# A change to a kernel

A Trainium2 kernel in raw Bass. Each change is traced through the code before it is run; then its result is given, and at the end why.

## The inputs

From the reference program:

~~~python
D_MODEL = 1024
BATCH = 1
SEQ = 256
DEPTH = 1
CTX_LEN = 256
GRID_W = 64
D_MIX = D_MODEL
RW_WIDTH = D_MIX // 2
RW_HEAD = 64
RW_HEADS = RW_WIDTH // RW_HEAD
DECAY_LORA = 64
AAA_LORA = 64
MLA_WIDTH = D_MIX - RW_WIDTH
MLA_HEADS = 8
QK_NOPE = 64
QK_ROPE = 32
QK_DIM = QK_NOPE + QK_ROPE
V_HEAD = MLA_WIDTH // MLA_HEADS
Q_LORA = 384
KV_LORA = 256
AXIS_DIM = QK_ROPE // 2
ROPE_THETA = 10000.0
Q_BLOCK = 128
NORM_EPS = 1e-6
LNX_EPS = 64e-5
ATTN_SCALE = QK_DIM ** -0.5
N_SHIFT = 3 * RW_WIDTH + 2 * DECAY_LORA + 2 * AAA_LORA
MLA_LAT = Q_LORA + KV_LORA + QK_ROPE
D_IN = N_SHIFT + RW_WIDTH + MLA_LAT + MLA_WIDTH
SPLITS = (N_SHIFT, N_SHIFT + RW_WIDTH, N_SHIFT + RW_WIDTH + MLA_LAT)
DEPTH_2 = 2
CHUNK = 64
SSM_WIDTH = D_MODEL // 4
SSM_GROUP = 16
SSM_GROUPS = SSM_WIDTH // SSM_GROUP
SSM_STATE = 64
GMLP_WIDTH = D_MODEL // 4
GMLP_HEADS = 4
GMLP_HEAD_DIM = GMLP_WIDTH // GMLP_HEADS
GMLP_WINDOW = 128
DIFF_WIDTH = D_MODEL // 2
DIFF_HEADS = 4
CONV_WIDTH = 3
def setup_inputs(seed=0):
    out = dict(first_inputs(seed))
    for name, value in second_inputs(seed + 1).items():
        if name != "x":
            out[name + "_2"] = value
    return out
def setup_inputs(seed=0):
    import zlib
    import numpy as np
    out = dict(_drawn_inputs(seed))
    spreads = {}
    factors = {'rw_w2': 8.0,
     'rw_a0': 7.277,
     'rw_kk': 5.737,
     'rw_ka': 6.059,
     'rw_lnx_g': 4.962,
     'rw_lnx_b': 8.0,
     'mla_q_norm_g': 8.0,
     'mla_kv_norm_g': 8.0,
     'mla_w_uq': 2.908,
     'ssm_a_re_2': 64.0,
     'ssm_a_im_2': 29.216,
     'ssm_log_dt_2': 29.504,
     'ssm_b_re_2': 40.856,
     'ssm_b_im_2': 43.128,
     'ssm_c_re_2': 40.608,
     'ssm_c_im_2': 41.2,
     'ssm_b_glu_2': 43.393,
     'gmlp_v_g_2': 5.746,
     'gmlp_b_s_2': 5.228,
     'q_norm_g_2': 4.509,
     'k_norm_g_2': 4.938,
     'subln_g_2': 4.937,
     'ffn_norm_g_2': 3.231,
     'conv_b_2': 3.173}
    for name, (base, spread) in spreads.items():
        noise = np.random.default_rng([zlib.crc32(name.encode()), seed]).standard_normal(out[name].shape)
        drawn = base * np.exp(spread * noise) if base else spread * noise
        out[name] = jnp.asarray(drawn.astype(out[name].dtype))
    for name, factor in factors.items():
        out[name] = (out[name] * factor).astype(out[name].dtype)
    return out
~~~

## The kernel

This version passes the check below. Parts that the changes do not touch are left out, as marked.

~~~python
from contextlib import ExitStack
from itertools import count as count_from
import math
import numpy as np
import concourse.bass as bass
from concourse import mybir
ALU = mybir.AluOpType
ACT = mybir.ActivationFunctionType
F32 = mybir.dt.float32
U8 = mybir.dt.uint8
AX_X = mybir.AxisListType.X
MUL, ADD, SUB, MAX, POW = ALU.mult, ALU.add, ALU.subtract, ALU.max, ALU.pow
P = 128
D = 1024
SEQ = 256
KD = D // P
RW, HEAD, HEADS = 512, 64, 8
RB = RW // P
N_SHIFT = 3 * RW + 256
Q_LORA, KV_LORA, ROPE = 384, 256, 32
QK = 96
ATTN_SCALE = QK ** -0.5
LNX_EPS = 64e-5
EPS = 1e-6
DECAY = math.exp(-0.5)
DEPTH = 2
SSM, GROUPS, STATE = 256, 16, 64
ST = GROUPS * STATE // P
D_FF = 2816
FB = D_FF // P
PAIRS = 2
UP_TILES = FB // PAIRS
DOWN_K = 4
DOWN_TILES = -(-FB // DOWN_K)
RING_1, RING_2 = 3, 4
SLOT = KD * 512
TWO_PI = 2.0 * math.pi
TWO_PI_DOWN = 6.2831845
ROUND = 1.5 * 2.0 ** 23
PI_PARTS = (6.28125, 0.0019350051879882812, TWO_PI - 6.28125 - 0.0019350051879882812)
GELU_C = math.sqrt(2.0 / math.pi)
# ... lines 42 to 47 left out
    at = 0
# ... lines 49 to 52 left out
CONST = {}
at = 0
# ... lines 55 to 60 left out
N_CONST = at
def shape_constants():
    c = np.zeros((P, N_CONST), np.float32)
    i = np.arange(P)
    def put(name, a):
        c[:a.shape[0], CONST[name]:CONST[name] + a.shape[1]] = a
# ... lines 67 to 85 left out
    put("time", np.tile(np.arange(256, dtype=np.float32), (P, 1)))
# ... lines 87 to 95 left out
    late = np.zeros((1, 256), np.float32)
# ... lines 97 to 103 left out
    tiles = []
    def add(name, src, k, cols):
        s = src.rearrange("(k p) n -> p k n", p=P)
        half = (k + 1) // 2
        tiles.append((name, [((0, half * cols), (half, cols), s[:, 0:half, :]), ((half * cols, k * cols), (k - half, cols), s[:, half:k, :])]))
    def add_ada(n):
        add(("ada", n), w["ada_w"][0, :, 512 * n:512 * n + 512], KD, 512)
# ... lines 111 to 138 left out
PROJ = [[("w", 0, 0, 128, 512), ("a", 0, 128, 128, 512), ("g", 0, 256, 128, 256), ("g", 1, 384, 128, 256)],
# ... lines 140 to 145 left out
MU_BLOCK = {"r": 0, "k": 4, "v": 8, "w": 12, "a": 13}
SHIFTED = [(k, i) for tile in PROJ for k, i, *_ in tile if k in MU_BLOCK]
GATES = [(k, i) for tile in PROJ for k, i, *_ in tile if k in ("g", "gm")]
LATENTS = [(k, i) for tile in PROJ for k, i, *_ in tile if k in ("cq", "ckv", "kr")]
US = {key: n + 1 for n, key in enumerate(SHIFTED)}
ORDER = ((2, 3, 0, 1), (3, 2, 1, 0))
LEVELS = 6
SEMAPHORES = """angle_raw a_bar_sc act_T angle b_spread bk_ch bonus_in c0 c_masked c_silu c_tanh consts crow d_bias d_hat d_rstd d_var
 d_w decays derived dt_exp e_made g_tanh gelu_in gelu_tanh h0 hp_pads k_tok kk_rn kk_sq kkf lam_exp lam_sum
 levels lora lw_in m_bias m_prob mix_gmlp mix_rw mix_ssm mod_cols out_done p2_load pads params_1 params_2 q2
 q_tok qk_rot qk_rstd qk_var rotated rotated_used rstd_1 rstd_a rstd_f rstd_lat s_in s_out scanned sine ssq ssq_a
 ssq_f tables u_theta us var_1 var_a var_f vec_step vg_n vg_rstd vg_var weights_used x1 x_in xs xs_a y_cubic
 y_gelu y_hat y_rstd y_tanh y_var""".split()
def build(nc, w, consts, levels, out):
    tiles = weight_tiles(w)
# ... lines 161 to 170 left out
    with ExitStack() as ctx:
        def sb(name, shape, dt=F32):
            return ctx.enter_context(nc.sbuf_tensor(name, shape, dt))
# ... lines 174 to 180 left out
        small = sb("small", [P, 512])
        NW = 30600
        work = sb("work", [P, NW])
        def take_work(at, *shape):
            n = int(np.prod(shape))
            assert at + n <= NW, (at, n)
            v = work[:, at:at + n]
            if len(shape) > 1:
                names = "abcd"[:len(shape)]
                v = v.rearrange(f"p ({' '.join(names)}) -> p {' '.join(names)}", **{k: m for k, m in zip(names, shape)})
            return v
        def C(name, n=P, rows=P):
            return con[0:rows, CONST[name]:CONST[name] + n]
        def col(name, n=1, i=0):
            a = COLS_1[name] + i
            return prm[:, a:a + n]
        bank = [ctx.enter_context(nc.psum_tensor(f"bank{b}", [P, 512], F32)) for b in range(8)]
        S = {n: ctx.enter_context(nc.semaphore(n)) for n in SEMAPHORES}
        bank_full = [ctx.enter_context(nc.semaphore(f"bank_full{b}")) for b in range(8)]
        bank_free = [ctx.enter_context(nc.semaphore(f"bank_free{b}")) for b in range(8)]
        slot_full = [ctx.enter_context(nc.semaphore(f"slot_full{s}")) for s in range(RING_2)]
        turns = {"short": 0, "long": 0}
        place = {}
        def turn(key, pool="short"):
            first, n = (0, 6) if pool == "short" else (6, 2)
            b, use = first + turns[pool] % n, turns[pool] // n
            turns[pool] += 1
            assert key not in place, key
            place[key] = (b, use + 1)
            return bank_free[b], use
        def bank_of(key):
            return bank[place[key][0]]
        def filling(key):
            return bank_full[place[key][0]], 1
        def when_full(key):
            return bank_full[place[key][0]], place[key][1]
        def emptying(key):
            return bank_free[place[key][0]], 1
        def when_empty(key):
            return bank_free[place[key][0]], place[key][1]
        vec_steps = count_from(1)
        def slot(n):
            s = slot_of[n]
            return ring[:, s * SLOT:(s + 1) * SLOT] if s < RING_1 else work[:, NW - (RING_2 - s) * SLOT:NW - (RING_2 - s - 1) * SLOT]
# ... lines 225 to 266 left out
        QM, AK = take_work(A0 + 5120, 2, 8, P), take_work(A0 + 7168, 2, 8, P)
        RBm, RKm = take_work(A0 + 9216, 2, 8, P), take_work(A0 + 11264, 2, 8, P)
        NT = take_work(A0 + 13312, 2, 2, 4, P)
        TM, XM = take_work(A0 + 15360, 2, 4, P), take_work(A0 + 16384, 2, 4, P)
# ... lines 271 to 283 left out
        M0 = 2576
# ... lines 285 to 288 left out
        v2 = take_work(M0 + 5632, 2, 512)
# ... lines 290 to 294 left out
        G0 = M0 + 16640
        m1, m2, xr = take_work(G0, 512), take_work(G0 + 512, 512), take_work(G0 + 1024, 512)
        gs = take_work(G0 + 1536, 2, 512)
        pr1, pr2 = take_work(G0 + 2560, 2, 512), take_work(G0 + 3584, 2, 512)
        qT2, kT2 = xnT[:, 0:4, :], xnT[:, 4:8, :]
        H0 = G0 + 4608
        prob2, wT2 = take_work(H0, 2, 512), take_work(H0 + 1024, 2, 512)
        o2 = qkr[:, 0]
        junk2, bexp = take_work(H0, D), take_work(H0 + 1024, 2, 2, 4, 32)
        tabs = take_work(H0 + 1536, 2, 2, 2, 64)
        xs2 = take_work(G0 + 2048, 2, D)
        rot = take_work(G0 + 1536, 2, 8, 64)
        ang = take_work(G0, ST, SEQ)
# ... lines 308 to 312 left out
        def shift_dest(key):
            kind, i = key
            return {"w": usw, "a": usa}[kind] if kind in "wa" else {"k": kb, "v": vb, "r": rb}[kind][:, i, :]
# ... lines 316 to 318 left out
        def k2(l, name, n=1, i=0):
            base = (COLS_2A["all"] + COLS_2B["all"]) * l
            if name in COLS_2A:
                return prm2[:, base + COLS_2A[name] + i:base + COLS_2A[name] + i + n]
            base += COLS_2A["all"]
            return prm2[:, base + COLS_2B[name] + i:base + COLS_2B[name] + i + n]
# ... lines 325 to 327 left out
        def _(pe):
# ... lines 329 to 331 left out
            def weights(name, *shape):
                n = index[name]
                assert n == used[0], (name, n, used[0])
                used[0] += 1
                pe.wait_ge(slot_full[slot_of[n]], 32 * fills[n])
                v = slot(n)[:, 0:int(np.prod(shape))]
                return v.rearrange("p (k n) -> p k n", k=shape[0])
            def weights_done(key=None, ins=None):
                if ins is not None:
                    ins.then_inc(S["weights_used"], 1)
                    partly[0] += 1
                released.append((bank_full[place[key][0]], place[key][1]) if ins is None else (S["weights_used"], partly[0]))
# ... lines 344 to 346 left out
            b = bank_of("ccol")
            tr(b[:, 0:16], crow[0:16, :], ident[0:16, 0:16]).then_inc(*filling("ccol"))
            pe.wait_ge(*when_empty("ccol"))
            cc = small[:, 0:16].rearrange("p (j k) -> p k j", j=2)
            def modulation_rows(n):
                wt = weights(("ada", n), KD, 512)
                pe.wait_ge(*turn(("mod_row", n)))
                b = bank_of(("mod_row", n))
                for k in range(KD):
                    ins = mm(b[0:2, :], cc[:, k, :], wt[:, k, :], start=(k == 0), stop=(k == KD - 1))
                ins.then_inc(*filling(("mod_row", n)))
                weights_done(("mod_row", n))
            def modulation_columns(key, rows, ns):
                for n in ns:
                    pe.wait_ge(*when_empty(("mod_row", n)))
                pe.wait_ge(*turn(key))
                b = bank_of(key)
                for m in range(4 * len(ns)):
                    ins = tr(b[:, 2 * m:2 * m + 2], rows[0:2, P * m:P * m + P], ident[0:2, 0:2])
                ins.then_inc(*filling(key))
# ... lines 367 to 370 left out
            b = bank_of("prm")
            tr(b[:, 0:COLS_1["all"]], prow[0:COLS_1["all"], :], ident[0:COLS_1["all"], 0:COLS_1["all"]]).then_inc(*filling("prm"))
            pe.wait_ge(S["params_2"], 16 * 24)
            pe.wait_ge(*turn("prm2"))
# ... lines 375 to 479 left out
            N = 2 * HEADS
# ... lines 481 to 512 left out
            def decays_and_rates(i, d):
                c, n, lo = ORDER[d][i], 2 * i + d, 64 * d
                for key, wl, src in (("lw", 0, usw), ("la", 1, usa)):
                    pe.wait_ge(*turn((key, n)))
                    b = bank_of((key, n))
                    for k in range(RB):
                        ins = mm(b[:, P * k:P * k + P], lora[lo:lo + 64, wl, P * k:P * k + P], src[lo:lo + 64, P * c:P * c + P],
                                 start=True, stop=True)
                    ins.then_inc(*filling((key, n)))
# ... lines 522 to 539 left out
                    def gram(key, left, right):
                        pe.wait_ge(*turn(key))
                        b = bank_of(key)
                        lo = 64 * key[2]
                        for j in range(4):
                            ins = mm(b[:, P * j:P * j + P], left[lo:lo + 64, j, :], right[lo:lo + 64, j, :], start=True, stop=True)
                        ins.then_inc(*filling(key))
# ... lines 547 to 668 left out
            def project_out(l, name, tag):
                for j in range(2):
                    wt = weights((name, j) if l is None else (name, l, j), KD, 512)
                    for t in range(2):
                        pe.wait_ge(*turn((tag, l, j, t)))
                        b = bank_of((tag, l, j, t))
                        for k in range(KD):
                            ins = mm(b[:, :], mixT[:, k, P * t:P * t + P], wt[:, k, :], start=(k == 0), stop=(k == KD - 1))
                        ins.then_inc(*filling((tag, l, j, t)))
                    weights_done((tag, l, j, 1))
# ... lines 679 to 684 left out
            for l in range(DEPTH):
                def to_channels(key, norm):
                    pe.wait_ge(S["xs_a"], 2 * norm + 2)
                    for j in range(4):
                        pe.wait_ge(*turn((key, l, j)))
                        b = bank_of((key, l, j))
                        for i in range(2):
                            for t in range(2):
                                ins = tr(b[:, (2 * i + t) * P:(2 * i + t + 1) * P], xs2[:, t, P * (2 * j + i):P * (2 * j + i) + P], ident)
                        ins.then_inc(*filling((key, l, j)))
                    for j in range(4):
                        pe.wait_ge(*when_empty((key, l, j)))
# ... lines 697 to 705 left out
                def token_rows(n, cols, t):
                    if t == 0:
                        wt_now[0] = weights(("in2", l, n), KD, cols)
                    pe.wait_ge(*turn(("tok", l, n, t)))
                    b = bank_of(("tok", l, n, t))
                    for k in range(KD):
                        ins = mm(b[:, 0:cols], xnT[:, k, P * t:P * t + P], wt_now[0][:, k, :], start=(k == 0), stop=(k == KD - 1))
                    ins.then_inc(*filling(("tok", l, n, t)))
                    if t == 1:
                        weights_done(("tok", l, n, 1))
# ... lines 716 to 743 left out
                pe.wait_ge(*when_empty(("cT", l)))
                pe.wait_ge(*turn(("ssm_y", l), "long"))
                y = bank_of(("ssm_y", l))
                for s in range(ST + 2):
# ... lines 748 to 793 left out
                        ins.then_inc(*filling(("qkT", l, c, j)))
                for c in range(2):
                    for j in range(2):
                        pe.wait_ge(*when_empty(("qkT", l, c, j)))
                for t in range(2):
                    pe.wait_ge(*when_empty(("tok", l, 4, t)))
                for i in range(8 + 2):
                    if i < 8:
                        t, h = i // 4, i % 4
                        keys = P * (t + 1)
                        for c in range(2):
                            lo = 64 * c
                            pe.wait_ge(*turn(("ds", l, i, c)))
                            b = bank_of(("ds", l, i, c))
                            mm(b[:, 0:keys], qT2[lo:lo + 64, h, P * t:P * t + P], kT2[lo:lo + 64, h, 0:keys], start=True, stop=False)
                            ins = mm(b[:, keys - P:keys], C("late", 128, 1), C("late", 256, 1)[:, 128:256], start=False, stop=True)
                            ins.then_inc(*filling(("ds", l, i, c)))
                    if 1 <= i <= 8:
                        n = i - 1
                        pe.wait_ge(S["d_w"], 8 * l + n + 1)
                        pe.wait_ge(*turn(("dwT", l, n)))
                        b = bank_of(("dwT", l, n))
                        for k in range(n // 4 + 1):
                            ins = tr(b[:, P * k:P * k + P], prob2[:, n % 2, P * k:P * k + P], ident)
                        ins.then_inc(*filling(("dwT", l, n)))
                    if i >= 2:
                        n = i - 2
                        t, h = n // 4, n % 4
                        pe.wait_ge(*when_empty(("dwT", l, n)))
                        if h == 0:
                            pe.wait_ge(*turn(("do", l, t), "long"))
                            b_o = bank_of(("do", l, t))
                        for k in range(t + 1):
                            ins = mm(b_o[:, P * h:P * h + P], wT2[:, n % 2, P * k:P * k + P], v2[:, k, P * h:P * h + P], start=(k == 0), stop=(k == t))
                        if h == 3:
                            ins.then_inc(*filling(("do", l, t)))
                pe.wait_ge(S["d_hat"], 2 * (l + 1))
                for j in range(2):
                    pe.wait_ge(*turn(("doT", l, j)))
                    b = bank_of(("doT", l, j))
                    for i in range(2):
                        for t in range(2):
# ... lines 836 to 878 left out
        def _(act):
            A = nc.scalar
# ... lines 881 to 907 left out
            act.wait_ge(S["crow"], 32)
            A.activation(cth[0:16, :], crow[0:16, :], ACT.Tanh, scale=0.5).then_inc(S["c_tanh"], 1)
            act.wait_ge(S["x_in"], 32)
            for t in range(4):
                A.activation(junk, xc[:, t, :], ACT.Square, accum_out=small[:, 112 + t:113 + t]).then_inc(S["ssq"], 1)
                act.wait_ge(S["ssq"], t + 1)
            act.wait_ge(S["mod_cols"], 1)
# ... lines 915 to 978 left out
            N = 2 * HEADS
# ... lines 980 to 991 left out
            def tanh_rows(n):
                d = n % 2
                if n:
                    act.wait_ge(S["bk_ch"], n)
                for key, dst, c0 in (("lw", thw, 88), ("la", tha, 96)):
                    act.wait_ge(*when_full((key, n)))
                    b = bank_of((key, n))
                    for k in range(RB):
                        ins = A.activation(dst[:, k, :], b[:, P * k:P * k + P], ACT.Tanh, scale=0.5, bias=small[:, c0 + RB * d + k:c0 + RB * d + k + 1])
                    ins.then_inc(*emptying((key, n)))
            for i in range(4):
# ... lines 1003 to 1033 left out
                for d in range(2):
                    for g in range(2):
                        key = ("rhs", 2 * i + d, g)
                        act.wait_ge(*when_full(key))
                        b = bank_of(key)
                        A.activation(rhs_sb[:, d, SEQ * g:SEQ * g + SEQ], b[:, 0:SEQ], ACT.Copy).then_inc(*emptying(key))
            for j in range(2):
                act.wait_ge(*when_full(("yT", j)))
# ... lines 1042 to 1046 left out
            for j in range(2):
                act.wait_ge(*when_full(("gate_b", j)))
                b = bank_of(("gate_b", j))
                A.activation(gate_b[:, 512 * j:512 * j + 512], b[:, :], ACT.Copy).then_inc(*emptying(("gate_b", j)))
            act.wait_ge(S["x1"], 2)
            for t in range(2):
                A.activation(junk, xc[:, t, :], ACT.Square, accum_out=small[:, 240 + t:241 + t]).then_inc(S["ssq_f"], 1)
                act.wait_ge(S["ssq_f"], t + 1)
            def state_parameters(l):
                act.wait_ge(S["p2_load"], 16 * P2_DMAS * (l + 1))
                A.activation(small[:, 384:400], ldt_b, ACT.Exp).then_inc(S["dt_exp"], 1)
                act.wait_ge(S["u_theta"], l + 1)
                A.activation(small[:, 440:448], small[:, 432:440], ACT.Exp)
                A.activation(small[:, 464:480], small[:, 448:464], ACT.Sin, scale=TWO_PI_DOWN).then_inc(S["a_bar_sc"], 1)
            act.wait_ge(S["h0"], 2)
            for l in range(DEPTH):
                def square_sums(norm):
                    for t in range(2):
                        A.activation(junk2, xc[:, t, :], ACT.Square, accum_out=small[:, 256 + t:257 + t]).then_inc(S["ssq_a"], 1)
                        act.wait_ge(S["ssq_a"], 2 * norm + t + 1)
                def channels_even(key, gain):
                    for j in range(0, 4, 2):
                        act.wait_ge(*when_full((key, l, j)))
                        b = bank_of((key, l, j))
                        for i in range(2):
                            k = 2 * j + i
                            ins = A.activation(xnT[:, k, :], b[:, SEQ * i:SEQ * i + SEQ], ACT.Copy, scale=k2(l, gain, 1, k))
                        ins.then_inc(*emptying((key, l, j)))
# ... lines 1075 to 1081 left out
                for m in range(2):
                    act.wait_ge(*when_full(("u", l, m)))
                    b = bank_of(("u", l, m))
                    A.activation(uT[:, m, :], b[:, 0:SEQ], ACT.Copy).then_inc(*emptying(("u", l, m)))
                for m in range(2):
                    act.wait_ge(*when_full(("u", l, 2 + m)))
                    b = bank_of(("u", l, 2 + m))
                    A.activation(ug[:, m, :], b[:, 0:SEQ], ACT.Copy).then_inc(*emptying(("u", l, 2 + m)))
                for t in range(2):
                    key = ("tok", l, 1, t)
                    act.wait_ge(*when_full(key))
                    b = bank_of(key)
                    A.activation(vg[:, t, :], b[:, 0:SEQ], ACT.Copy).then_inc(*emptying(key))
                key = ("cT", l)
                act.wait_ge(*when_full(key))
                b = bank_of(key)
                A.activation(cT[:, 0].rearrange("p a b -> p (a b)"), b[:, 0:256], ACT.Copy)
                A.activation(cT[:, 1].rearrange("p a b -> p (a b)"), b[:, 0:256], ACT.Copy, scale=-1.0)
                A.activation(cT[:, 2].rearrange("p a b -> p (a b)"), b[:, 256:512], ACT.Copy, scale=-1.0).then_inc(*emptying(key))
                key = ("bT", l)
                act.wait_ge(*when_full(key))
                b = bank_of(key)
                A.activation(bT.rearrange("p a b c -> p (a b c)"), b[:, :], ACT.Copy).then_inc(*emptying(key))
                act.wait_ge(S["angle"], 2 * l + 1)
                A.activation(csc[:, :, 1, :], ang, ACT.Sin, scale=TWO_PI_DOWN).then_inc(S["sine"], 1)
                for c in range(2):
                    for t in range(2):
                        key = ("tok", l, 2 + c, t)
                        act.wait_ge(*when_full(key))
                        b = bank_of(key)
                        A.activation(qk[:, c, t, :], b[:, :], ACT.Copy).then_inc(*emptying(key))
                    if c == 0:
                        act.wait_ge(S["angle"], 2 * l + 2)
                        A.activation(csc[:, :, 0, :], ang, ACT.Sin, scale=TWO_PI_DOWN)
                        A.activation(csc[:, :, 2, :], ang, ACT.Sin, scale=TWO_PI_DOWN).then_inc(S["tables"], 1)
                for t in range(2):
                    key = ("tok", l, 4, t)
                    act.wait_ge(*when_full(key))
                    b = bank_of(key)
                    A.activation(v2[:, t, :], b[:, :], ACT.Copy).then_inc(*emptying(key))
                act.wait_ge(S["y_cubic"], l + 1)
                A.activation(m2, m2, ACT.Tanh, scale=GELU_C).then_inc(S["y_tanh"], 1)
                act.wait_ge(S["derived"], l + 1)
                act.wait_ge(*when_full(("glu", l)))
# ... lines 1126 to 1129 left out
                for c in range(2):
                    for j in range(2):
                        key = ("qkT", l, c, j)
                        act.wait_ge(*when_full(key))
                        b = bank_of(key)
                        A.activation((qT2, kT2)[c][:, 2 * j:2 * j + 2, :].rearrange("p a b -> p (a b)"), b[:, :], ACT.Copy).then_inc(*emptying(key))
                act.wait_ge(S["lam_sum"], l + 1)
                A.activation(small[:, 362:364], small[:, 360:362], ACT.Exp).then_inc(S["lam_exp"], 1)
                act.wait_ge(S["derived"], l + 1)
                for i in range(8 + 1):
                    if i < 8:
                        keys = P * (i // 4 + 1)
                        act.wait_ge(S["d_bias"], 8 * l + i + 1)
                        for c in range(2):
                            q = 2 * (i % 2) + c
                            act.wait_ge(*when_full(("ds", l, i, c)))
                            b = bank_of(("ds", l, i, c))
                            A.activation(prob2[:, i % 2, SEQ * c:SEQ * c + keys], b[:, 0:keys], ACT.Exp,
                                               bias=small[:, 332 + q:333 + q], scale=0.125, accum_out=small[:, 336 + q:337 + q]).then_inc(*emptying(("ds", l, i, c)))
                    if i >= 1:
                        key = ("dwT", l, i - 1)
                        keys = P * ((i - 1) // 4 + 1)
                        act.wait_ge(*when_full(key))
                        b = bank_of(key)
                        A.activation(wT2[:, (i - 1) % 2, 0:keys], b[:, 0:keys], ACT.Copy).then_inc(*emptying(key))
                for j in range(2):
                    act.wait_ge(*when_full(("doT", l, j)))
                    b = bank_of(("doT", l, j))
                    A.activation(mixT[:, 4 + 2 * j:6 + 2 * j, :].rearrange("p a b -> p (a b)"), b[:, :], ACT.Copy, scale=small[:, 366:367]).then_inc(*emptying(("doT", l, j)))
                for t in range(2):
                    act.wait_ge(*when_empty(("out2", l, 1, t)))
# ... lines 1161 to 1163 left out
                def gelu_part(m):
                    act.wait_ge(S["gelu_in"], FB * l + m + 1)
                    A.activation(ge[:, m % 2, 1, :], ge[:, m % 2, 0, :], ACT.Tanh, scale=GELU_C).then_inc(S["gelu_tanh"], 1)
                for m in range(FB):
                    act.wait_ge(*when_full(("up", l, m)))
# ... lines 1169 to 1180 left out
        def _(vec):
            V = nc.vector
            TS, TT, STT, TC = V.tensor_scalar, V.tensor_tensor, V.scalar_tensor_tensor, V.tensor_copy
            def per(v, n, count):
                return v.rearrange("p (c o) -> p c o", o=1).to_broadcast([P, count, n])
            def rep(v, count):
                return v.rearrange("p (o n) -> p o n", o=1).to_broadcast([P, count, v.shape[1]])
            vec.wait_ge(S["c_tanh"], 1)
            STT(out=crow[0:16, :], in0=cth[0:16, :], scalar=1.0, in1=crow[0:16, :], op0=ADD, op1=MUL).then_inc(S["c_silu"], 1)
            vec.wait_ge(*when_full("ccol"))
            b = bank_of("ccol")
            TS(small[:, 0:16], b[:, 0:16], 0.5, None, MUL).then_inc(*emptying("ccol"))
            def take_row(n, dst):
                vec.wait_ge(*when_full(("mod_row", n)))
                b = bank_of(("mod_row", n))
                TC(dst, b[0:2, :]).then_inc(*emptying(("mod_row", n)))
# ... lines 1197 to 1228 left out
            vec.wait_ge(*when_empty("mod"))
            STT(out=small[:, 16:24], in0=small[:, 16:24], scalar=1.0, in1=col("norm_g", 8), op0=ADD, op1=MUL).then_inc(S["vec_step"], 1)
            vec.wait_ge(S["vec_step"], next(vec_steps))
            ins = STT(out=small[:, 24:32], in0=small[:, 24:32], scalar=1.0, in1=col("norm_g", 8), op0=ADD, op1=MUL)
# ... lines 1233 to 1242 left out
            for blocks in PROJ:
                for kind, i, off, rows_, toks in blocks:
                    key = (kind, i)
                    if kind in MU_BLOCK:
# ... lines 1247 to 1249 left out
                        u = ubuf[:, shifted % 2, 0:segs, :]
                        STT(out=dst, in0=u[:, :, 0:SEQ], scalar=col("mu_prev", 1, m), in1=dst, op0=MUL, op1=ADD).then_inc(S["vec_step"], 1)
                        vec.wait_ge(S["vec_step"], next(vec_steps))
                        STT(out=dst, in0=u[:, :, 2:SEQ + 2], scalar=col("mu_next", 1, m), in1=dst, op0=MUL, op1=ADD).then_inc(S["us"], 1)
                        shifted += 1
                        if kind == "k":
# ... lines 1256 to 1315 left out
            N = 2 * HEADS
            def take_o(k):
                vec.wait_ge(*when_full(("o", k)))
                b = bank_of(("o", k))
                STT(out=mixT[:, 4 + k, :], in0=b[:, 0:SEQ], scalar=0.5, in1=gm[:, k, :], op0=MUL, op1=MUL).then_inc(*emptying(("o", k)))
# ... lines 1321 to 1325 left out
                    V.tensor_reduce(small[:, 164 + q:165 + q], b[:, :], AX_X, MAX, negate=True).then_inc(S["vec_step"], 1)
# ... lines 1327 to 1345 left out
            def gram(dst, key, mask):
                vec.wait_ge(*when_full(key))
                b = bank_of(key)
                TT(dst, b[:, :].rearrange("p (a b) -> p a b", a=4), rep(C(mask), 4), MUL).then_inc(*emptying(key))
            def log_decays(n):
                vec.wait_ge(*when_empty(("la", n)))
                TS(thw, thw, -0.5 * DECAY, -0.5 * DECAY, MUL, ADD).then_inc(S["vec_step"], 1)
                vec.wait_ge(S["vec_step"], next(vec_steps))
                for k in range(RB):
                    ins = V.tensor_tensor_scan(LL[:, k, :], C("ones"), thw[:, k, :], 0.0, MUL, ADD)
                ins.then_inc(S["vec_step"], 1)
                vec.wait_ge(S["vec_step"], next(vec_steps))
            def center(n):
                d = n % 2
                dec = small[:, 132 + 8 * d:140 + 8 * d]
                TC(dec[:, 0:4], LL[:, :, 63]).then_inc(S["vec_step"], 1)
                vec.wait_ge(S["vec_step"], next(vec_steps))
                TT(dec[:, 4:8], LL[:, :, 127], dec[:, 0:4], SUB).then_inc(S["vec_step"], 1)
                vec.wait_ge(S["vec_step"], next(vec_steps))
                TT(LL, LL, per(dec[:, 0:4], P, 4), SUB).then_inc(S["vec_step"], 1)
                vec.wait_ge(S["vec_step"], next(vec_steps))
                TT(thw, LL, thw, SUB).then_inc(S["decays"], 1)
# ... lines 1368 to 1470 left out
                V.tensor_reduce(mean, y3, AX_X, ADD).then_inc(S["vec_step"], 1)
# ... lines 1472 to 1478 left out
                V.tensor_reduce(var, q3, AX_X, ADD).then_inc(S["vec_step"], 1)
# ... lines 1480 to 1523 left out
                def sc(a, n=8):
                    return small[:, a:a + n]
# ... lines 1526 to 1603 left out
            for l in range(DEPTH):
                def norm(n):
                    vec.wait_ge(S["ssq_a"], 2 * n + 2)
                    TS(small[:, 256:258], small[:, 256:258], 1.0 / D, EPS, MUL, ADD).then_inc(S["var_a"], 1)
                    vec.wait_ge(S["rstd_a"], n + 1)
                    for t in range(2):
                        TS(xs2[:, t, :], xc[:, t, :], small[:, 258 + t:259 + t], None, MUL).then_inc(S["xs_a"], 1)
                def channels_odd(key, gain):
                    for j in range(1, 4, 2):
                        vec.wait_ge(*when_full((key, l, j)))
                        b = bank_of((key, l, j))
                        for i in range(2):
                            k = 2 * j + i
                            ins = TS(xnT[:, k, :], b[:, SEQ * i:SEQ * i + SEQ], k2(l, gain, 1, k), None, MUL)
                        ins.then_inc(*emptying((key, l, j)))
# ... lines 1619 to 1654 left out
                vec.wait_ge(S["vec_step"], next(vec_steps))
                V.tensor_reduce(small[:, 360:362], lam_b[:, 0:2, :], AX_X, ADD).then_inc(S["lam_sum"], 1)
                TS(small[:, 366:367], k2(l, "sub_g"), 1.0 - lam_init, None, MUL).then_inc(S["vec_step"], 1)
                vec.wait_ge(S["vec_step"], next(vec_steps))
# ... lines 1659 to 1690 left out
                for t in range(2):
                    STT(out=vtmp[:, 0:SEQ], in0=vg[:, t, :], scalar=1.0, in1=vg[:, t, :], op0=MUL, op1=MUL, accum_out=small[:, 260 + t:261 + t]).then_inc(S["vec_step"], 1)
                    vec.wait_ge(S["vec_step"], next(vec_steps))
                TS(small[:, 260:262], small[:, 260:262], 1.0 / SEQ, EPS, MUL, ADD).then_inc(S["vg_var"], 1)
# ... lines 1695 to 1697 left out
                for c in range(2):
                    vec.wait_ge(*when_empty(("tok", l, 2 + c, 1)))
                    for t in range(2):
                        TT(vtmp, qk[:, c, t, :], qk[:, c, t, :], MUL).then_inc(S["vec_step"], 1)
                        vec.wait_ge(S["vec_step"], next(vec_steps))
                        a = 264 + 16 * c + 8 * t
                        V.tensor_reduce(small[:, a:a + 8], vtmp.rearrange("p (h n) -> p h n", h=8), AX_X, ADD).then_inc(S["vec_step"], 1)
                        vec.wait_ge(S["vec_step"], next(vec_steps))
                TS(small[:, 264:296], small[:, 264:296], 1.0 / 64, EPS, MUL, ADD).then_inc(S["qk_var"], 1)
                vec.wait_ge(S["y_tanh"], l + 1)
                STT(out=m2, in0=m2, scalar=1.0, in1=m1, op0=ADD, op1=MUL).then_inc(S["vec_step"], 1)
                vec.wait_ge(S["vec_step"], next(vec_steps))
                TS(mixT[:, 0:2, :].rearrange("p a b -> p (a b)"), m2, 0.5, None, MUL).then_inc(S["y_gelu"], 1)
# ... lines 1711 to 1726 left out
                vec.wait_ge(S["y_gelu"], l + 1)
                STT(out=m1, in0=m1, scalar=1.0, in1=mixT[:, 0:2, :].rearrange("p a b -> p (a b)"), op0=ADD, op1=MUL).then_inc(S["vec_step"], 1)
                vec.wait_ge(S["vec_step"], next(vec_steps))
                TS(mixT[:, 0:2, :].rearrange("p a b -> p (a b)"), m1, 0.5, None, MUL).then_inc(S["mix_ssm"], 1)
# ... lines 1731 to 1745 left out
                def attention_out(t):
                    key = ("do", l, t)
                    vec.wait_ge(*when_full(key))
                    b = bank_of(key)
                    o = o2[:, t, :].rearrange("p (h n) -> p h n", h=4)
                    TC(o2[:, t, :], b[:, :]).then_inc(*emptying(key))
                    vec.wait_ge(*when_empty(key))
                    TT(rot[:, 0].rearrange("p a b -> p (a b)"), o2[:, t, :], o2[:, t, :], MUL).then_inc(S["vec_step"], 1)
                    vec.wait_ge(S["vec_step"], next(vec_steps))
                    a = 344 + 4 * t
                    V.tensor_reduce(small[:, a:a + 4], rot[:, 0].rearrange("p a b -> p (a b)").rearrange("p (h n) -> p h n", h=4), AX_X, ADD).then_inc(S["vec_step"], 1)
                    vec.wait_ge(S["vec_step"], next(vec_steps))
                    TS(small[:, a:a + 4], small[:, a:a + 4], 1.0 / 128, EPS, MUL, ADD).then_inc(S["d_var"], 1)
                    vec.wait_ge(S["d_rstd"], 2 * l + t + 1)
                    TT(o, o, per(small[:, 352 + 4 * t:356 + 4 * t], 128, 4), MUL).then_inc(S["d_hat"], 1)
                for i in range(8 + 1):
                    if i < 8:
                        keys, q = P * (i // 4 + 1), 2 * (i % 2)
                        for c in range(2):
                            vec.wait_ge(*when_full(("ds", l, i, c)))
                            b = bank_of(("ds", l, i, c))
                            V.tensor_reduce(small[:, 328 + q + c:329 + q + c], b[:, 0:keys], AX_X, MAX, negate=True).then_inc(S["vec_step"], 1)
                            vec.wait_ge(S["vec_step"], next(vec_steps))
                        TS(small[:, 332 + q:334 + q], small[:, 328 + q:330 + q], 0.125, None, MUL).then_inc(S["d_bias"], 1)
                    if i >= 1:
                        n = i - 1
                        keys, q = P * (n // 4 + 1), 2 * (n % 2)
                        vec.wait_ge(*when_empty(("ds", l, n, 0)))
                        vec.wait_ge(*when_empty(("ds", l, n, 1)))
                        V.reciprocal(small[:, 340 + q:342 + q], small[:, 336 + q:338 + q]).then_inc(S["vec_step"], 1)
                        vec.wait_ge(S["vec_step"], next(vec_steps))
                        TT(small[:, 341 + q:342 + q], small[:, 341 + q:342 + q], small[:, 364:365], MUL).then_inc(S["vec_step"], 1)
                        vec.wait_ge(S["vec_step"], next(vec_steps))
                        p0, p1 = prob2[:, n % 2, 0:keys], prob2[:, n % 2, SEQ:SEQ + keys]
                        TS(p1, p1, small[:, 341 + q:342 + q], None, MUL).then_inc(S["vec_step"], 1)
                        vec.wait_ge(S["vec_step"], next(vec_steps))
                        STT(out=p0, in0=p0, scalar=small[:, 340 + q:341 + q], in1=p1, op0=MUL, op1=ADD).then_inc(S["d_w"], 1)
                attention_out(0)
                attention_out(1)
                for j in range(2):
                    for t in range(2):
                        vec.wait_ge(*when_full(("out2", l, j, t)))
                        b = bank_of(("out2", l, j, t))
# ... lines 1789 to 1793 left out
                def gate_part(m):
                    vec.wait_ge(S["gelu_tanh"], FB * l + m + 1)
                    p = m % 2
                    STT(out=ge[:, p, 1, :], in0=ge[:, p, 1, :], scalar=1.0, in1=cv[:, p, 0, :], op0=ADD, op1=MUL).then_inc(S["vec_step"], 1)
                    vec.wait_ge(S["vec_step"], next(vec_steps))
                    STT(out=actT[:, m, :], in0=ge[:, p, 1, :], scalar=0.5, in1=cv[:, p, 1, :], op0=MUL, op1=MUL).then_inc(S["act_T"], 1)
                for m in range(FB):
                    p = m % 2
# ... lines 1802 to 1826 left out
        def _(pool):
            G = nc.gpsimd
            def rsqrt(out_, in_):
                rows, n = in_.shape
                return G.tensor_tensor(out_, in_, C("negpow", 1, rows).to_broadcast([rows, n]), POW)
# ... lines 1832 to 1848 left out
            for l in range(DEPTH):
# ... lines 1850 to 1852 left out
                G.tensor_tensor(ang, small[:, 448:456].rearrange("p (c o) -> p c o", o=1).to_broadcast([P, ST, SEQ]),
                                     C("time", SEQ).rearrange("p (o n) -> p o n", o=1).to_broadcast([P, ST, SEQ]), MUL).then_inc(S["angle_raw"], 1)
                for s in range(ST):
                    pool.wait_ge(S["scanned"], ST * l + s + 1)
# ... lines 1857 to 1875 left out
                def go(dst, src):
                    sp.dma_start(dst, src).then_inc(S["p2_load"], 16)
                    count[0] += 1
                def spread(src, rows, n):
                    return src.rearrange("(o n) -> o n", o=1).to_broadcast([rows, n])
# ... lines 1881 to 1917 left out
NAMES = """x c ctx c_ctx ada_w ada_b norm_g w_in shift_mu rw_w0 rw_w2 rw_a0 rw_a2 rw_kk rw_ka rw_rk rw_lnx_g rw_lnx_b
# ... lines 1919 to 1921 left out
def kernel(**inputs):
    import concourse.bacc as bacc
    from concourse.bass_utils import run_bass_kernel_spmd
    nc = bacc.Bacc("TRN2", target_bir_lowering=False, num_devices=1)
    arrays = {n: np.ascontiguousarray(inputs[n]) for n in NAMES}
    floats, masks = shape_constants()
    arrays["constants"], arrays["level_masks"] = floats, masks
    aps = {n: nc.dram_tensor(f"in_{n}", a.shape, mybir.dt.from_np(a.dtype), kind="ExternalInput").ap() for n, a in arrays.items()}
    out = nc.dram_tensor("out_0", (1, SEQ, D), F32, kind="ExternalOutput").ap()
    build(nc, aps, aps["constants"], aps["level_masks"], out)
    r = run_bass_kernel_spmd(nc, [{f"in_{n}": a for n, a in arrays.items()}], core_ids=[0])
    return r.results[0]["out_0"]
~~~

## The check

Each version is built for the chip and then run in the instruction-level simulator with its race detector on. The run must end, and the outputs must be finite and agree with the reference within bounds. A version can fail by a data race, a semaphore race, a deadlock, NaN or inf, wrong values, a read of memory that it has not written, or a refusal by the build. The simulator fills memory that was never written with NaN and refuses most reads of bytes that still belong to an earlier tile.

## Change 1, to the kernel above

~~~diff
--- before.py
+++ after.py
@@ -149,6 +149,7 @@
 LATENTS = [(k, i) for tile in PROJ for k, i, *_ in tile if k in ("cq", "ckv", "kr")]
 US = {key: n + 1 for n, key in enumerate(SHIFTED)}
 ORDER = ((2, 3, 0, 1), (3, 2, 1, 0))
+SCORES = [(0, (0, 1, 2, 3))] * 2 + [(1, (0, 1))] * 2 + [(1, (2, 3))] * 2
 LEVELS = 6
 SEMAPHORES = """angle_raw a_bar_sc act_T angle b_spread bk_ch bonus_in c0 c_masked c_silu c_tanh consts crow d_bias d_hat d_rstd d_var
  d_w decays derived dt_exp e_made g_tanh gelu_in gelu_tanh h0 hp_pads k_tok kk_rn kk_sq kkf lam_exp lam_sum
@@ -298,7 +299,8 @@
         pr1, pr2 = take_work(G0 + 2560, 2, 512), take_work(G0 + 3584, 2, 512)
         qT2, kT2 = xnT[:, 0:4, :], xnT[:, 4:8, :]
         H0 = G0 + 4608
-        prob2, wT2 = take_work(H0, 2, 512), take_work(H0 + 1024, 2, 512)
+        probs = (take_work(M0 + 10496, 4, 2, P), take_work(M0 + 11520, 4, 2, SEQ))
+        wT2 = take_work(M0 + 13568, 3, 512)
         o2 = qkr[:, 0]
         junk2, bexp = take_work(H0, D), take_work(H0 + 1024, 2, 2, 4, 32)
         tabs = take_work(H0 + 1536, 2, 2, 2, 64)
@@ -797,36 +799,42 @@
                         pe.wait_ge(*when_empty(("qkT", l, c, j)))
                 for t in range(2):
                     pe.wait_ge(*when_empty(("tok", l, 4, t)))
-                for i in range(8 + 2):
-                    if i < 8:
-                        t, h = i // 4, i % 4
-                        keys = P * (t + 1)
+                for n in range(6):
+                    pe.wait_ge(*turn(("ds", l, n)))
+                    if n % 2 == 0:
+                        continue
+                    t, heads = SCORES[n]
+                    keys = P * (t + 1)
+                    for a, h in enumerate(heads):
                         for c in range(2):
-                            lo = 64 * c
-                            pe.wait_ge(*turn(("ds", l, i, c)))
-                            b = bank_of(("ds", l, i, c))
-                            mm(b[:, 0:keys], qT2[lo:lo + 64, h, P * t:P * t + P], kT2[lo:lo + 64, h, 0:keys], start=True, stop=False)
-                            ins = mm(b[:, keys - P:keys], C("late", 128, 1), C("late", 256, 1)[:, 128:256], start=False, stop=True)
-                            ins.then_inc(*filling(("ds", l, i, c)))
-                    if 1 <= i <= 8:
-                        n = i - 1
-                        pe.wait_ge(S["d_w"], 8 * l + n + 1)
-                        pe.wait_ge(*turn(("dwT", l, n)))
-                        b = bank_of(("dwT", l, n))
-                        for k in range(n // 4 + 1):
-                            ins = tr(b[:, P * k:P * k + P], prob2[:, n % 2, P * k:P * k + P], ident)
-                        ins.then_inc(*filling(("dwT", l, n)))
-                    if i >= 2:
-                        n = i - 2
-                        t, h = n // 4, n % 4
-                        pe.wait_ge(*when_empty(("dwT", l, n)))
-                        if h == 0:
-                            pe.wait_ge(*turn(("do", l, t), "long"))
-                            b_o = bank_of(("do", l, t))
-                        for k in range(t + 1):
-                            ins = mm(b_o[:, P * h:P * h + P], wT2[:, n % 2, P * k:P * k + P], v2[:, k, P * h:P * h + P], start=(k == 0), stop=(k == t))
-                        if h == 3:
-                            ins.then_inc(*filling(("do", l, t)))
+                            lo, b = 64 * c, bank_of(("ds", l, n - 1 + c))
+                            ins = mm(b[:, keys * a:keys * a + keys], qT2[lo:lo + 64, h, P * t:P * t + P], kT2[lo:lo + 64, h, 0:keys], start=True, stop=True)
+                            if h == heads[-1]:
+                                ins.then_inc(*filling(("ds", l, n - 1 + c)))
+                def weighted_values(n):
+                    pe.wait_ge(S["d_w"], 3 * l + n + 1)
+                    pe.wait_ge(*turn(("dwT", l, n)))
+                    b = bank_of(("dwT", l, n))
+                    t, heads = (0, range(4)) if n == 0 else (1, range(2 * n - 2, 2 * n))
+                    for q, (h, k) in enumerate((h, k) for h in heads for k in range(t + 1)):
+                        ins = tr(b[:, P * q:P * q + P], probs[t][:, h, 0, P * k:P * k + P], ident)
+                    ins.then_inc(*filling(("dwT", l, n)))
+                def gather_values(n):
+                    pe.wait_ge(*when_empty(("dwT", l, n)))
+                    t, heads = (0, range(4)) if n == 0 else (1, range(2 * n - 2, 2 * n))
+                    if n < 2:
+                        pe.wait_ge(*turn(("do", l, t), "long"))
+                    b = bank_of(("do", l, t))
+                    for q, (h, k) in enumerate((h, k) for h in heads for k in range(t + 1)):
+                        ins = mm(b[:, P * h:P * h + P], wT2[:, n, P * q:P * q + P], v2[:, k, P * h:P * h + P], start=(k == 0), stop=(k == t))
+                    if n != 1:
+                        ins.then_inc(*filling(("do", l, t)))
+                weighted_values(0)
+                weighted_values(1)
+                gather_values(0)
+                weighted_values(2)
+                gather_values(1)
+                gather_values(2)
                 pe.wait_ge(S["d_hat"], 2 * (l + 1))
                 for j in range(2):
                     pe.wait_ge(*turn(("doT", l, j)))
@@ -1136,22 +1144,28 @@
                 act.wait_ge(S["lam_sum"], l + 1)
                 A.activation(small[:, 362:364], small[:, 360:362], ACT.Exp).then_inc(S["lam_exp"], 1)
                 act.wait_ge(S["derived"], l + 1)
-                for i in range(8 + 1):
-                    if i < 8:
-                        keys = P * (i // 4 + 1)
-                        act.wait_ge(S["d_bias"], 8 * l + i + 1)
-                        for c in range(2):
-                            q = 2 * (i % 2) + c
-                            act.wait_ge(*when_full(("ds", l, i, c)))
-                            b = bank_of(("ds", l, i, c))
-                            A.activation(prob2[:, i % 2, SEQ * c:SEQ * c + keys], b[:, 0:keys], ACT.Exp,
-                                               bias=small[:, 332 + q:333 + q], scale=0.125, accum_out=small[:, 336 + q:337 + q]).then_inc(*emptying(("ds", l, i, c)))
-                    if i >= 1:
-                        key = ("dwT", l, i - 1)
-                        keys = P * ((i - 1) // 4 + 1)
-                        act.wait_ge(*when_full(key))
-                        b = bank_of(key)
-                        A.activation(wT2[:, (i - 1) % 2, 0:keys], b[:, 0:keys], ACT.Copy).then_inc(*emptying(key))
+                def score_weights(n):
+                    t, heads = SCORES[n]
+                    c, keys = n % 2, P * (t + 1)
+                    act.wait_ge(S["d_bias"], 6 * l + n + 1)
+                    act.wait_ge(*when_full(("ds", l, n)))
+                    b = bank_of(("ds", l, n))
+                    for a, h in enumerate(heads):
+                        q = 8 * t + 4 * c + h
+                        ins = A.activation(probs[t][:, h, c, :], b[:, keys * a:keys * a + keys], ACT.Exp,
+                                           bias=small[:, 16 + q:17 + q], scale=0.125, accum_out=small[:, 32 + q:33 + q])
+                    ins.then_inc(*emptying(("ds", l, n)))
+                def take_weights(n):
+                    key = ("dwT", l, n)
+                    act.wait_ge(*when_full(key))
+                    b = bank_of(key)
+                    A.activation(wT2[:, n, :], b[:, :], ACT.Copy).then_inc(*emptying(key))
+                for n in range(5):
+                    score_weights(n)
+                take_weights(0)
+                score_weights(5)
+                take_weights(1)
+                take_weights(2)
                 for j in range(2):
                     act.wait_ge(*when_full(("doT", l, j)))
                     b = bank_of(("doT", l, j))
@@ -1758,28 +1772,42 @@
                     TS(small[:, a:a + 4], small[:, a:a + 4], 1.0 / 128, EPS, MUL, ADD).then_inc(S["d_var"], 1)
                     vec.wait_ge(S["d_rstd"], 2 * l + t + 1)
                     TT(o, o, per(small[:, 352 + 4 * t:356 + 4 * t], 128, 4), MUL).then_inc(S["d_hat"], 1)
-                for i in range(8 + 1):
-                    if i < 8:
-                        keys, q = P * (i // 4 + 1), 2 * (i % 2)
-                        for c in range(2):
-                            vec.wait_ge(*when_full(("ds", l, i, c)))
-                            b = bank_of(("ds", l, i, c))
-                            V.tensor_reduce(small[:, 328 + q + c:329 + q + c], b[:, 0:keys], AX_X, MAX, negate=True).then_inc(S["vec_step"], 1)
-                            vec.wait_ge(S["vec_step"], next(vec_steps))
-                        TS(small[:, 332 + q:334 + q], small[:, 328 + q:330 + q], 0.125, None, MUL).then_inc(S["d_bias"], 1)
-                    if i >= 1:
-                        n = i - 1
-                        keys, q = P * (n // 4 + 1), 2 * (n % 2)
-                        vec.wait_ge(*when_empty(("ds", l, n, 0)))
-                        vec.wait_ge(*when_empty(("ds", l, n, 1)))
-                        V.reciprocal(small[:, 340 + q:342 + q], small[:, 336 + q:338 + q]).then_inc(S["vec_step"], 1)
-                        vec.wait_ge(S["vec_step"], next(vec_steps))
-                        TT(small[:, 341 + q:342 + q], small[:, 341 + q:342 + q], small[:, 364:365], MUL).then_inc(S["vec_step"], 1)
-                        vec.wait_ge(S["vec_step"], next(vec_steps))
-                        p0, p1 = prob2[:, n % 2, 0:keys], prob2[:, n % 2, SEQ:SEQ + keys]
-                        TS(p1, p1, small[:, 341 + q:342 + q], None, MUL).then_inc(S["vec_step"], 1)
-                        vec.wait_ge(S["vec_step"], next(vec_steps))
-                        STT(out=p0, in0=p0, scalar=small[:, 340 + q:341 + q], in1=p1, op0=MUL, op1=ADD).then_inc(S["d_w"], 1)
+                def score_max(n):
+                    t, heads = SCORES[n]
+                    keys, q, m = P * (t + 1), 8 * t + 4 * (n % 2) + heads[0], len(heads)
+                    vec.wait_ge(*when_full(("ds", l, n)))
+                    s = bank_of(("ds", l, n))[:, :].rearrange("p (m k) -> p m k", m=m)
+                    TS(s[0:64, :, keys - 64:keys], C("ones", 64, 64).rearrange("p (o k) -> p o k", o=1).to_broadcast([64, m, 64]), -1e30, None, MUL).then_inc(S["vec_step"], 1)
+                    vec.wait_ge(S["vec_step"], next(vec_steps))
+                    V.tensor_reduce(small[:, q:q + m], s, AX_X, MAX, negate=True).then_inc(S["vec_step"], 1)
+                    vec.wait_ge(S["vec_step"], next(vec_steps))
+                    TS(small[:, 16 + q:16 + q + m], small[:, q:q + m], 0.125, None, MUL).then_inc(S["d_bias"], 1)
+                def combine(t, n, heads):
+                    for d in (n, n + 1):
+                        vec.wait_ge(*when_empty(("ds", l, d)))
+                    q, m = 8 * t + heads[0], len(heads)
+                    both = [small[:, a + 8 * t:a + 8 * t + 8].rearrange("p (c h) -> p c h", c=2)[:, :, heads[0]:heads[0] + m] for a in (48, 32)]
+                    V.reciprocal(*both).then_inc(S["vec_step"], 1)
+                    vec.wait_ge(S["vec_step"], next(vec_steps))
+                    odd = small[:, 52 + q:52 + q + m]
+                    TS(odd, odd, small[:, 364:365], None, MUL).then_inc(S["vec_step"], 1)
+                    vec.wait_ge(S["vec_step"], next(vec_steps))
+                    for h in heads:
+                        p1 = probs[t][:, h, 1, :]
+                        ins = TS(p1, p1, small[:, 52 + 8 * t + h:53 + 8 * t + h], None, MUL)
+                    ins.then_inc(S["vec_step"], 1)
+                    vec.wait_ge(S["vec_step"], next(vec_steps))
+                    for h in heads:
+                        p0, p1 = probs[t][:, h, 0, :], probs[t][:, h, 1, :]
+                        ins = STT(out=p0, in0=p0, scalar=small[:, 48 + 8 * t + h:49 + 8 * t + h], in1=p1, op0=MUL, op1=ADD)
+                    ins.then_inc(S["d_w"], 1)
+                for n in range(4):
+                    score_max(n)
+                combine(0, 0, (0, 1, 2, 3))
+                score_max(4)
+                score_max(5)
+                combine(1, 2, (0, 1))
+                combine(1, 4, (2, 3))
                 attention_out(0)
                 attention_out(1)
                 for j in range(2):
~~~

### Trace

1. Hunks in order.
   - `SCORES` lists six score groups: (t, heads), with c = n % 2.
   - Layout: `prob2` is replaced by `probs`, at `M0 + 10496` and `M0 + 11520`. `wT2` moves to `M0 + 13568` and has three 512-column slots.
   - PE: sixteen `ds` turns become six and eight `dwT` become three. The `late` matmul goes. `d_w` is counted 3 per layer.
   - ACT: `d_bias` is counted 6 per layer. Bias and sums move to `small[:, 16:48]`.
   - DVE: `score_max` masks inside PSUM, and `combine` works on several heads. Maxima, biases, sums and reciprocals occupy `small[:, 0:64]`.

2. Space. M0 = 2576, so probs[0] is 13072..14096 (4·2·128 = 1024), probs[1] is 14096..16144 (4·2·256 = 2048) and wT2 is 16144..17680 (3·512). G0 = 19216, so all three end below it. `v2` is 8208..9232. Ring slot 3 begins at 30600 − 4096 = 26504. No printed buffer with a printed address is hit.

3. Which buffer used this area before? Lines 285 to 294 are only partly printed. `csc` has 8·3·256 = 6144 columns by its use, and G0 − 6144 is exactly M0 + 10496, which suggests it but does not prove it. If so, is `csc` dead? ACT writes probs only after `d_bias`, which follows the `ds` matmuls. Earlier ACT waited for `y_cubic` and for `("glu", l)` full, results that come from the finished SSM output, for which all rotations through `csc` must have been consumed. In the next layer, ACT writes `csc` after `angle`, in a layer whose norm needs the residual after attention. That orders it behind the probs and wT2 reads. The address stays unseen.

4. PE scores. n = 0: turn only. n = 1: turn, then heads 0..3 and c = 0, 1, into banks of `ds` 0 and 1, columns 128a..128a+128. The last is 384..512, one full bank. n = 3: t = 1, heads 0, 1, columns 0..256 and 256..512. n = 5: heads 2, 3. `if h == heads[-1]` puts one increment on each bank. The Trainium skill (TensorE page) states that matmuls complete in program order, so the last covers the earlier ones. Each bank takes writes from one row tile only (lo = 0 or 64), so the different-row-tile collision does not arise. Each matmul has start and stop both true. A later start clears only bits, and nothing accumulates afterwards.

5. Is the mask still applied before max and exp? `score_max(n)` waits `when_full`, views the bank as [P, m, keys] (4 × 128 or 2 × 256), and writes `s[0:64, :, keys - 64:keys]` with 1·(−1e30). This is a 4-byte DVE write to PSUM, which is legal, with its single tensor input in SBUF. `C("ones", 64, 64)` gives rows 0..63 and 64 columns, and the scan already reads 128 columns of it, multiplying by it as ones. The old mask was an outer product over the last P keys. The values of `late` are left out (shape_constants); its two halves fit a query half against a key half for CHUNK = 64. The `vec_step` wait comes before the reduce. exp(0.125·(−1e30) + bias) is 0, so no infinity arises: the diagonal block always leaves 64 live keys.

6. Indices in `small`. For n = 3: q = 8 + 4 + 0 = 12, m = 2, so maxima go to 12..14 and biases to 28..30. ACT reads 16 + 8 + 4 + h = 28, 29 and writes sums to 44, 45. n = 5 gives 14..16, 30..32 and sums 46, 47. `combine(1, 2, (0, 1))`: `both` is [P, 2, 2], over 56..64 out and 40..48 in, taking h = 0, 1 of each c: out 56, 57, 60, 61 and in 40, 41, 44, 45. `odd` begins at 52 + 8 = 60. p1 uses 52 + 8 + h = 60, 61 and p0 uses 56, 57. All agree.

7. Are columns 0..63 free by then? Printed users are `cc` (0:16) and the modulated norm gains (16:32), all in the first block. Printed layer users begin at 256. PE's reads of `cc` end in `mod_row` fills for which DVE waits. Columns 32..63 may be named in omitted lines, and those cannot be judged.

8. Could the three-engine order lock up? DVE: max 0..3, combine 0, max 4, 5, combine, combine. ACT: exp 0..4, take 0, exp 5, take 1, take 2.
   - Combine 0 needs `ds` 0 and 1 emptied. ACT exp 0 and 1 need `d_bias` 6l+1 and 6l+2, already given.
   - Exp 4 needs 6l+5, given by max 4 after combine 0.
   - Take 0 needs PE's `weighted_values(0)`, hence `d_w` 3l+1 from combine 0 and the bank that exp 0 freed.
   - Exp 5 needs max 5, which depends on ACT's exps only through combine 0, hence on exps 0 and 1.
   - Combine at 2 needs exps 2 and 3; combine at 4 needs exps 4 and 5.
   - PE: `gather_values(0)` needs take 0. `weighted_values(2)` needs `d_w` 3l+3, hence exp 5, which stands before take 1.
   No cycle. For l = 1 the counts begin at 6 and 3, matching the totals left by l = 0.

9. Banks. For `ds` and `dwT` the short pool now advances 9 per layer, not 24. Does that matter? All users go through `turn` and `place`, so the rotation may start elsewhere. `dwT` 0 to 2 take the banks of `ds` 0 to 2, each awaited by `bank_free`, raised by the ACT read that ends the use. DVE's mask write and reduce precede that read through `d_bias`. `do` keeps two long turns: n = 0 and n = 1. n = 2 reuses the second, and only n = 0 and n = 2 increment it.

10. Weights and values. n = 0: q = 0..3 are heads with k = 0. n = 1: (0,0), (0,1), (1,0), (1,1). PE fills all 512 columns, ACT copies all 512, and gather uses the same enumeration. `start=(k == 0)` then k = 1 run adjacently per head, so a later head's clear cannot interrupt an accumulating pair.

11. Is `p1` visible to the STT? The last TS raises `vec_step`, and DVE is a strict FIFO by the Trainium skill (TensorE page), so its completion covers the other heads. `d_w` sits on the last STT in the same way. In `score_max` there are two increments with two `next(vec_steps)`, and in `combine` three with three. Each `vec_step` increment is awaited at once, so no two meet one wait.

12. Weighing. The riskiest access is `probs` and `wT2` over the area at M0 + 10496. ACT's earlier `act.wait_ge(*when_full(("glu", l)))` closes it if that area is `csc`. Next come columns 32..63 of `small`. Printed lines show matching counts, indices and banks, and no fault. The forecast is that the version passes, with the omitted layout as the remaining doubt.

Verdict before the run: it passes the check (chance of passing: 83 in 100).

### Result

The version passed the check. It also gave the right result on a Trainium2 chip.

## Why change 1 passed

A near version failed with a data race:

~~~text
PsumBankConflict: PSUM bank conflict (core 0): PE WRITE(bank0) and the earlier PE WRITE(bank0) both use PSUM bank 0, partitions 0-31, and nothing orders them: the earlier instruction is PE instruction #2705 and engine PE is only synchronized with PE instructions through #2704. PSUM collision: two Tensor Engine matmuls from different row tiles (stationary operands at SBUF partitions 0 and 64, tiling mode 64x128) write the same PSUM bank quadrant (partitions 0-127 and 0-127) without ordering. The PE array runs different row tiles of one tiling mode concurrently; on trn2 this is NRT error 1004 (PSUM_COLLISION) at 4 or more fp32 columns per matmul and silently wrong sums at 1-2 columns.
[cut]
~~~

From that version to this one:

~~~diff
--- before.py
+++ after.py
@@ -150,5 +150,5 @@
 US = {key: n + 1 for n, key in enumerate(SHIFTED)}
 ORDER = ((2, 3, 0, 1), (3, 2, 1, 0))
-SCORES = [((0, 1), 128), ((2, 3), 128)] + [((h,), 256) for h in range(4)]
+SCORES = [(0, (0, 1, 2, 3))] * 2 + [(1, (0, 1))] * 2 + [(1, (2, 3))] * 2
 LEVELS = 6
 SEMAPHORES = """angle_raw a_bar_sc act_T angle b_spread bk_ch bonus_in c0 c_masked c_silu c_tanh consts crow d_bias d_hat d_rstd d_var
@@ -802,12 +802,14 @@
                 for n in range(6):
                     pe.wait_ge(*turn(("ds", l, n)))
-                    b = bank_of(("ds", l, n))
-                    heads, keys = SCORES[n]
-                    t = keys // P - 1
+                    if n % 2 == 0:
+                        continue
+                    t, heads = SCORES[n]
+                    keys = P * (t + 1)
                     for a, h in enumerate(heads):
                         for c in range(2):
-                            lo, o = 64 * c, (2 * a + c) * keys
-                            ins = mm(b[:, o:o + keys], qT2[lo:lo + 64, h, P * t:P * t + P], kT2[lo:lo + 64, h, 0:keys], start=True, stop=True)
-                    ins.then_inc(*filling(("ds", l, n)))
+                            lo, b = 64 * c, bank_of(("ds", l, n - 1 + c))
+                            ins = mm(b[:, keys * a:keys * a + keys], qT2[lo:lo + 64, h, P * t:P * t + P], kT2[lo:lo + 64, h, 0:keys], start=True, stop=True)
+                            if h == heads[-1]:
+                                ins.then_inc(*filling(("ds", l, n - 1 + c)))
                 def weighted_values(n):
                     pe.wait_ge(S["d_w"], 3 * l + n + 1)
@@ -1144,13 +1146,13 @@
                 act.wait_ge(S["derived"], l + 1)
                 def score_weights(n):
-                    heads, keys = SCORES[n]
+                    t, heads = SCORES[n]
+                    c, keys = n % 2, P * (t + 1)
                     act.wait_ge(S["d_bias"], 6 * l + n + 1)
                     act.wait_ge(*when_full(("ds", l, n)))
                     b = bank_of(("ds", l, n))
                     for a, h in enumerate(heads):
-                        for c in range(2):
-                            q = 8 * (keys // P - 1) + 2 * h + c
-                            ins = A.activation(probs[keys // P - 1][:, h, c, :], b[:, (2 * a + c) * keys:(2 * a + c + 1) * keys], ACT.Exp,
-                                               bias=small[:, 16 + q:17 + q], scale=0.125, accum_out=small[:, 32 + q:33 + q])
+                        q = 8 * t + 4 * c + h
+                        ins = A.activation(probs[t][:, h, c, :], b[:, keys * a:keys * a + keys], ACT.Exp,
+                                           bias=small[:, 16 + q:17 + q], scale=0.125, accum_out=small[:, 32 + q:33 + q])
                     ins.then_inc(*emptying(("ds", l, n)))
                 def take_weights(n):
@@ -1772,6 +1774,6 @@
                     TT(o, o, per(small[:, 352 + 4 * t:356 + 4 * t], 128, 4), MUL).then_inc(S["d_hat"], 1)
                 def score_max(n):
-                    heads, keys = SCORES[n]
-                    q, m = 8 * (keys // P - 1) + 2 * heads[0], 2 * len(heads)
+                    t, heads = SCORES[n]
+                    keys, q, m = P * (t + 1), 8 * t + 4 * (n % 2) + heads[0], len(heads)
                     vec.wait_ge(*when_full(("ds", l, n)))
                     s = bank_of(("ds", l, n))[:, :].rearrange("p (m k) -> p m k", m=m)
@@ -1784,18 +1786,19 @@
                     for d in (n, n + 1):
                         vec.wait_ge(*when_empty(("ds", l, d)))
-                    q, m = 8 * t + 2 * heads[0], 2 * len(heads)
-                    V.reciprocal(small[:, 48 + q:48 + q + m], small[:, 32 + q:32 + q + m]).then_inc(S["vec_step"], 1)
+                    q, m = 8 * t + heads[0], len(heads)
+                    both = [small[:, a + 8 * t:a + 8 * t + 8].rearrange("p (c h) -> p c h", c=2)[:, :, heads[0]:heads[0] + m] for a in (48, 32)]
+                    V.reciprocal(*both).then_inc(S["vec_step"], 1)
                     vec.wait_ge(S["vec_step"], next(vec_steps))
-                    odd = small[:, 48 + q:48 + q + m].rearrange("p (h c) -> p h c", c=2)[:, :, 1]
+                    odd = small[:, 52 + q:52 + q + m]
                     TS(odd, odd, small[:, 364:365], None, MUL).then_inc(S["vec_step"], 1)
                     vec.wait_ge(S["vec_step"], next(vec_steps))
                     for h in heads:
                         p1 = probs[t][:, h, 1, :]
-                        ins = TS(p1, p1, small[:, 49 + 8 * t + 2 * h:50 + 8 * t + 2 * h], None, MUL)
+                        ins = TS(p1, p1, small[:, 52 + 8 * t + h:53 + 8 * t + h], None, MUL)
                     ins.then_inc(S["vec_step"], 1)
                     vec.wait_ge(S["vec_step"], next(vec_steps))
                     for h in heads:
                         p0, p1 = probs[t][:, h, 0, :], probs[t][:, h, 1, :]
-                        ins = STT(out=p0, in0=p0, scalar=small[:, 48 + 8 * t + 2 * h:49 + 8 * t + 2 * h], in1=p1, op0=MUL, op1=ADD)
+                        ins = STT(out=p0, in0=p0, scalar=small[:, 48 + 8 * t + h:49 + 8 * t + h], in1=p1, op0=MUL, op1=ADD)
                     ins.then_inc(S["d_w"], 1)
                 for n in range(4):
~~~

The easiest place to break was the bank each score matmul writes. The two halves c = 0 and c = 1 read `qT2[lo:lo + 64, ...]` with `lo = 64 * c`, so they run on row tiles 0 and 64, issued alternately with no wait between them.

The line that keeps this right is `lo, b = 64 * c, bank_of(("ds", l, n - 1 + c))`: each bank takes writes from one row tile only within its turn. Both turns are taken first, because even n only waits and continues.

The near version used `b = bank_of(("ds", l, n))` for both c, with column offset `(2 * a + c) * keys`. Its message reports exactly that: two PE writes to bank 0, "stationary operands at SBUF partitions 0 and 64", unordered. Different columns do not help. The rule is in the message and in the Trainium skill's PSUM page: different row tiles may not write one bank at the same time. The message names instruction #2705 but no source line. The score matmuls are the only PE lines that differ between the two versions, and the changed version passed, so they are the pair.

The regrouping in `SCORES`, the sums at `8 * t + 4 * c + h` and `odd` at `52 + q` follow the new bank split.

The trace in hindsight. The forecast was right. Step 4 decided it: it names lo = 0 or 64 and one row tile per bank, the same fault the near version shows.

Step 2 is false at "ring slot 3 begins at 30600 − 4096 = 26504" only if SLOT differs; KD * 512 = 4096, so it stands. Recounted, the `small` indices of step 6, the nine short turns of step 9 (6 + 3 against 16 + 8 = 24) and the layer counts of step 8 agree with the code. 

Step 3 rested on a guess that the area was `csc`, step 5 on the unseen values of `late`, and step 7 on unseen users of columns 32 to 63. The pass shows that none of these made a fault in the simulator, though it does not confirm the guesses themselves, and the chip gave the right result.

To carry over. When score matmuls whose operands start at partitions 0 and 64 are packed into fewer PSUM banks, check that each bank receives writes from one row tile only unless something orders them, since disjoint columns do not separate them.
